# A change to a kernel

A Trainium2 kernel in Tile for eight cores. Each change is traced through the code before it is run; then its result is given, and at the end why.

## The inputs

From the reference program:

~~~python
D_MODEL = 1024
BATCH = 1
SEQ = 256
DEPTH = 1
MEM_LEN = 256
MOBA_HEADS = D_MODEL // 128
MOBA_HEAD_DIM = 64
MOBA_WIDTH = MOBA_HEADS * MOBA_HEAD_DIM
MOBA_BLOCK = 256
MOBA_TOPK = 3
MOBA_Q_CHUNK = 32
GLA_HEADS = 4
GLA_VAL_DIM = (D_MODEL // 2) // GLA_HEADS
GLA_KEY_DIM = GLA_VAL_DIM // 2
GLA_K_WIDTH = GLA_HEADS * GLA_KEY_DIM
GLA_V_WIDTH = GLA_HEADS * GLA_VAL_DIM
GLA_GATE_RANK = 16
GLA_GATE_TEMP = 16.0
GLA_CHUNK = 64
MIX_WIDTH = MOBA_WIDTH + GLA_V_WIDTH
IN_SPLITS = (MOBA_WIDTH, MOBA_WIDTH, MOBA_WIDTH, GLA_K_WIDTH, GLA_K_WIDTH, GLA_V_WIDTH, GLA_V_WIDTH, GLA_GATE_RANK)
IN_WIDTH = 3 * MOBA_WIDTH + 2 * GLA_K_WIDTH + 2 * GLA_V_WIDTH + GLA_GATE_RANK
XATTN_HEADS = 4
XATTN_HEAD_DIM = D_MODEL // XATTN_HEADS
D_FF = 4 * D_MODEL
LN_EPS = 1e-5
RMS_EPS = 1e-6
DEEPNORM_ALPHA = (2.0 * DEPTH) ** 0.25
DEEPNORM_BETA = (8.0 * DEPTH) ** -0.25
kernel_name = "hymba_moba_gla_deepnorm_layer"
_drawn_inputs = setup_float32
def setup_float32(seed: int = 0) -> dict:
    key = jax.random.key(0)
    ks = jax.random.split(key, 32)
    f32 = jnp.float32
    def nrm(k, shape, fan_in, gain=1.0):
        return jax.random.normal(k, shape, f32) * (gain * fan_in ** -0.5)
    L = DEPTH
    b = DEEPNORM_BETA
    in_gains = (1.0, 1.0, b, 1.0, 1.0, b, 1.0, 1.0)
    pieces = [nrm(ks[10 + i], (L, D_MODEL, w), D_MODEL, g) for i, (w, g) in enumerate(zip(IN_SPLITS, in_gains))]
    w_in = jnp.concatenate(pieces, axis=-1)
    xkv = jnp.concatenate([nrm(ks[20], (L, D_MODEL, D_MODEL), D_MODEL), nrm(ks[21], (L, D_MODEL, D_MODEL), D_MODEL, b)], axis=-1)
    return {
        "x": jax.random.normal(ks[0], (BATCH, SEQ, D_MODEL), f32),
        "mem": jax.random.normal(ks[1], (BATCH, MEM_LEN, D_MODEL), f32),
        "w_in": w_in,
        "w_gate_up": nrm(ks[2], (L, GLA_GATE_RANK, GLA_K_WIDTH), GLA_GATE_RANK),
        "b_gate": 0.1 * jax.random.normal(ks[3], (L, GLA_K_WIDTH), f32),
        "gla_norm_g": 1.0 + 0.02 * jax.random.normal(ks[4], (L, GLA_VAL_DIM), f32),
        "w_mix_o": nrm(ks[5], (L, MIX_WIDTH, D_MODEL), MIX_WIDTH, b),
        "ln1_g": 1.0 + 0.02 * jax.random.normal(ks[6], (L, D_MODEL), f32),
        "ln1_b": 0.02 * jax.random.normal(ks[7], (L, D_MODEL), f32),
        "w_xq": nrm(ks[8], (L, D_MODEL, D_MODEL), D_MODEL),
        "w_xkv": xkv,
        "w_xo": nrm(ks[9], (L, D_MODEL, D_MODEL), D_MODEL, b),
        "ln2_g": 1.0 + 0.02 * jax.random.normal(ks[22], (L, D_MODEL), f32),
        "ln2_b": 0.02 * jax.random.normal(ks[23], (L, D_MODEL), f32),
        "w_ff1": nrm(ks[24], (L, D_MODEL, D_FF), D_MODEL, b),
        "w_ff2": nrm(ks[25], (L, D_FF, D_MODEL), D_FF, b),
        "ln3_g": 1.0 + 0.02 * jax.random.normal(ks[26], (L, D_MODEL), f32),
        "ln3_b": 0.02 * jax.random.normal(ks[27], (L, D_MODEL), f32),
    }
def setup_float32(seed=0):
    import zlib
    import numpy as np
    out = dict(_drawn_inputs(seed))
    spreads = {}
    factors = {'w_gate_up': 2.839,
     'b_gate': 7.089,
     'gla_norm_g': 25.296,
     'ln1_g': 2.716,
     'ln1_b': 2.861,
     'ln2_g': 7.664,
     'ln2_b': 7.863,
     'ln3_g': 7.821,
     'ln3_b': 8.73}
    for name, (base, spread) in spreads.items():
        noise = np.random.default_rng([zlib.crc32(name.encode()), seed]).standard_normal(out[name].shape)
        drawn = base * np.exp(spread * noise) if base else spread * noise
        out[name] = __import__('jax').numpy.asarray(drawn.astype(out[name].dtype))
    for name, factor in factors.items():
        out[name] = (out[name] * factor).astype(out[name].dtype)
    return out
def setup_inputs():
    return {k: jnp.asarray(v).astype(jnp.bfloat16) for k, v in setup_float32(0).items()}
~~~

## The kernel

This version passes the check below.

~~~python
import ml_dtypes
import numpy as np
import concourse.bass as bass
import concourse.tile as tile
from concourse import mybir
BF = mybir.dt.bfloat16
F32 = mybir.dt.float32
AF = mybir.ActivationFunctionType
OP = mybir.AluOpType
AX = mybir.AxisListType
ET = mybir.EngineType
CORES = ("core_a", "core_b", "hbm")
PAIRS = ("core_a", "core_b")
ALPHA = 2.0 ** 0.25
LN_EPS = 1e-5
RMS_EPS = 1e-6
def input_shard_spec():
    return {
        "w_gate_up": (None, None, PAIRS),
        "b_gate": (None, PAIRS),
        "w_mix_o": (None, None, CORES),
        "w_xq": (None, None, PAIRS),
        "w_xo": (None, PAIRS, None),
        "w_ff1": (None, None, CORES),
        "w_ff2": (None, CORES, None),
    }
def _consts():
    bf = ml_dtypes.bfloat16
    p = np.arange(128)
    c = np.zeros((128, 260), np.float32)
    c[:, 0:128] = (p[None, :] >= p[:, None]) & (p[None, :] // 64 == p[:, None] // 64)
    c[:, 128:256] = (p[None, :] // 64 == p[:, None] // 64) / 128.0
    c[:, 256] = 1.0 / 1024
    c[:, 259] = 1.0 / 1024
    d = np.zeros((128, 1408), np.float32)
    for g in range(4):
        for q in range(4):
            for r4 in range(4):
                d[4 * g + r4 : 128 : 16, 32 * (4 * g + q) + 2 * (4 * r4 + q)] = 1
    for r in range(16):
        for k in range(8):
            d[16 * k + r, 512 + 128 * (k % 2) + 2 * (4 * r + k // 2)] = 1
    for r in range(16):
        d[r, 768 + 8 * r : 776 + 8 * r] = 1
    for i in range(2):
        for q in range(4):
            d[4 * i + q, 896 + 128 * i + 2 * q : 1024 + 128 * i : 8] = 1
    f = np.zeros((128, 130), np.float32)
    for r in range(8):
        f[2 * r, 0] = 1
        f[2 * r + 1, 1] = 1
        d[2 * r, 1152:1280] = 1
        d[2 * r + 1, 1280:1408] = 1
    f[:, 2:130] = (p[:, None] // 8 == p[None, :] // 8) / 4.0
    al = np.zeros((8, 128, 384), np.float32)
    for h in range(8):
        slope = 2.0 ** (-8.0 * (h + 1) / 8)
        for ti, (off, n) in enumerate(((0, 128), (128, 256))):
            e = (ti * 128 + p)[:, None] - np.arange(n)[None, :]
            al[h, :, off : off + n] = np.where(e >= 0, -slope * e, -1e30)
    return c.astype(bf), d.astype(bf), f, al.astype(bf)
def kernel(tc, ins, outs):
    nc = tc.nc
    G = [list(range(8))]
    pid = nc.partition_id()
    hh = pid // 2
    half = pid % 2
    cb, cd, cf, cal = _consts()
    tcb, tcd = nc.inline_tensor(cb, name="cbf"), nc.inline_tensor(cd, name="cbf2")
    tcf, tal = nc.inline_tensor(cf, name="cf32"), nc.inline_tensor(cal, name="calibi")
    V, A, P, T, SY = nc.vector, nc.scalar, nc.gpsimd, nc.tensor, nc.sync
    L, H = slice(0, 64), slice(64, 128)
    with (
        tc.sbuf_pool(name="sb", bufs=1) as sb,
        tc.psum_pool(name="pp", bufs=7) as pp,
        tc.psum_pool(name="pf", bufs=1) as pf,
    ):
        def S(name, shape, dt=BF):
            return sb.tile(shape, dt, name=name, tag=name)
        def ps(name):
            return pp.tile([128, 512], F32, name=name, tag="ps")
        def psb(name):
            return pp.tile([128, 1024], BF, name=name, tag="ps")
        def mm(out, lhsT, rhs, start=True, stop=True):
            T.matmul(out, lhsT, rhs, start=start, stop=stop)
        mixall = S("mixall", [128, 8, 256])
        v1all = S("v1all", [128, 8, 256])
        st1all = S("st1all", [16, 256], F32)
        attall = S("attall", [128, 8, 128])
        v2all = [S("v2all%d" % a, [128, 8, 128]) for a in range(2)]
        st2all = S("st2all", [16, 256], F32)
        ffall = [S("ffall%d" % a, [128, 1024]) for a in range(2)]
        x2all = S("x2all", [128, 2, 130])
        outall = [S("outall%d" % a, [128, 8, 256]) for a in range(2)]
        FILL = S("FILL", [128, 1])
        V.memset(FILL[:], 0.0)
        C = S("C", [128, 260])
        X = S("X", [128, 2, 1024])
        WI = S("WI", [128, 8, 608])
        P.memset(WI[:, :, 592:608], 0.0)
        WG = S("WG", [128, 64])
        P.memset(WG[:], 0.0)
        I = S("I", [128, 128])
        P.memset(I[:], 1.0)
        P.affine_select(I[:], I[:], [[-1, 128]], OP.is_equal, 0.0, base=0, channel_multiplier=1)
        I = I[:]
        ASD = S("ASD", [128, 2, 128])
        ASL = S("ASL", [128, 128])
        P.memset(ASD[:], 0.0)
        CE = S("CE", [128, 4], F32)
        P.memset(CE[:, 3:4], 60.0)
        P.memset(CE[:, 2:3], float(np.log(LN_EPS)))
        P.memset(CE[:, 0:1], LN_EPS / ALPHA**2)
        P.memset(CE[:, 1:2], RMS_EPS)
        EPS, REPS, LOGEPS, SIXTY = (CE[:, i : i + 1] for i in range(4))
        fb = pf.tile([128, 512], F32, name="fb", tag="fb")
        def fill(n):
            for _ in range(n):
                mm(fb[:], FILL[:].to_broadcast([128, 128]), FILL[:].to_broadcast([128, 512]))
        def after(d, earlier):
            tc.add_manual_dep(
                d.ins,
                earlier.ins.name,
                mybir.DependencyInfo(mybir.DependencyClass.Sync, mybir.DependencyReason.DATA),
                reason="keep the rings free for the exchange",
            )
        shared = [mixall, v1all, st1all, attall, *v2all, st2all, *ffall, x2all, *outall]
        with (
            tc.manual_schedule(engines={ET.PE, ET.DVE, ET.Activation, ET.SP}),
            tc.collective(replica_groups=G, shared_outs=[t[:] for t in shared], sems=14) as cc,
        ):
            sems = list(cc.sems)
            def bcast(out, in_, **kw):
                s = sems.pop(0)
                inc = cc.remote_dma_broadcast_einops(out, in_, remote_sem=s, **kw)
                trig = cc.last_trigger
                cc.wait_inc(s, inc, acquire=[out])
                return trig
            x = ins["x"][:][0].rearrange("(t p) c -> p t c", p=128)
            w_in = ins["w_in"][:][0].rearrange("(k p) f -> p k f", p=128)
            SY.dma_start(out=X[:, 0, 0:512], in_=x[:, 0, 0:512])
            A.dma_start(out=X[:, 0, 512:1024], in_=x[:, 0, 512:1024])
            SY.dma_start(out=X[:, 1, :], in_=x[:, 1, :])
            def wi(dst, n, src, eng=SY):
                eng.dma_start(out=WI[:, :, dst : dst + n], in_=w_in[:, :, bass.ds(src, n)])
            wi(576, 16, 3072, A)
            A.preload_act_table_set("natural_log_exp_and_others")
            wi(0, 64, pid * 64)
            wi(64, 64, 512 + pid * 64)
            for g in range(4):
                A.dma_start(out=WG[32 * g : 32 * g + 16], in_=ins["w_gate_up"][:][0])
            BG = S("BG", [128, 1])
            for p in (L, H):
                A.dma_start(out=BG[p, :], in_=ins["b_gate"][:].rearrange("o f -> f o"))
            wi(128, 64, 1536 + hh * 64)
            wi(192, 64, 1792 + hh * 64)
            AL = S("AL", [128, 384])
            SY.dma_start(out=AL[:], in_=tal[bass.ds(pid, 1)].rearrange("o p f -> (o p) f"))
            wi(448, 64, 2048 + (pid + 1 - 2 * half) * 64)
            wi(512, 64, 2048 + pid * 64)
            wi(320, 64, 2560 + pid * 64)
            wi(384, 64, 1024 + pid * 64)
            SY.dma_start(out=C[:], in_=tcb[:])
            GN = S("GN", [128, 1])
            for p in (L, H):
                SY.dma_start(out=GN[p, :], in_=ins["gla_norm_g"][:][:, bass.ds(half * 64, 64)].rearrange("o f -> f o"))
            MEM = S("MEM", [128, 2, 1024])
            SY.dma_start(out=MEM[:], in_=ins["mem"][:][0].rearrange("(t p) c -> p t c", p=128))
            VR = S("VR", [32, 128])
            for i, n in enumerate(("ln1_g", "ln1_b", "ln2_g", "ln2_b")):
                SY.dma_start(out=VR[8 * i : 8 * i + 8], in_=ins[n][:].rearrange("o (k f) -> (o k) f", k=8))
            WM = S("WM", [128, 8, 128])
            wm = ins["w_mix_o"][:][0]
            SY.dma_start(out=WM[L], in_=wm[0:512].rearrange("(k p) f -> p k f", p=64))
            SY.dma_start(out=WM[H], in_=wm[512:1024].rearrange("(k p) f -> p k f", p=64))
            xkv = ins["w_xkv"][:][0].rearrange("(k p) f -> p k f", p=128)
            wq = ins["w_xq"][:][0].rearrange("(k p) f -> p k f", p=128)
            WQ = S("WQ", [128, 8, 256])
            WK = S("WK", [128, 8, 256])
            WV = S("WV", [128, 8, 256])
            SY.dma_start(out=WK[:], in_=xkv[:, :, bass.ds(hh * 256, 256)])
            F = S("F", [16, 2], F32)
            FB = S("FB", [16, 256])
            E0, E1 = C[:, 256:258], C[:, 258:260]
            TRI = C[:, 0:128].bitcast(mybir.dt.uint16).rearrange("p (u t) -> p u t", u=2)
            SEL2, SELM, SELE, SEL2B = F[:, 0:2], FB[:, 0:128], FB[:, 128:256], FB[:, 0:256:128]
            def flip(dst, src, r, g, copy):
                t = psb("flip")
                for i in range(4):
                    k = 4 * g + i
                    T.transpose(t[:, i * 128 : i * 128 + 128], src[:, r, k * 128 : k * 128 + 128], I)
                return lambda: copy(
                    dst[:, 4 * g : 4 * g + 4, r * 128 : r * 128 + 128], t[:, 0:512].rearrange("p (k r) -> p k r", k=4)
                )
            fill(5)
            XT = S("XT", [128, 8, 256])
            for r in range(2):
                for g in range(2):
                    flip(XT, X, r, g, A.copy if g > r else V.tensor_copy)()
            gp = ps("gp")
            for k in range(8):
                g = slice(32 * (k % 4), 32 * (k % 4) + 32)
                mm(gp[g, 0:256], WI[:, k, 576:608], XT[:, k, :], start=k < 4, stop=k >= 4)
            BGF = S("BGF", [128, 1], F32)
            V.tensor_copy(BGF[:], BG[:])
            GLR = S("GLR", [128, 256])
            A.copy(GLR[:], gp[:, 0:256])
            mq = ps("mq")
            def moba(ks):
                for k in ks:
                    mm(mq[:, 0:256], WI[:, k, 0:128], XT[:, k, :], start=k == 0, stop=k == 7)
            def halves(name, lo):
                t = ps(name)
                for k in range(8):
                    for b, p in enumerate((L, H)):
                        mm(t[p, 0:128], WI[:, k, lo : lo + 64], XT[:, k, 128 * b : 128 * b + 128], start=k == 0, stop=k == 7)
                return t
            moba(range(5))
            zp = ps("zp")
            mm(zp[L, 0:128], WG[:], GLR[:, 0:128])
            mm(zp[H, 0:128], WG[:], GLR[:, 128:256])
            moba(range(5, 8))
            gq = halves("gq", 128)
            gk = halves("gk", 192)
            QK = S("QK", [64, 2, 256])
            ZA = S("ZA", [128, 128], F32)
            ZM = S("ZM", [128, 128], F32)
            A.activation(ZA[:], zp[:, 0:128], AF.Abs, bias=BGF[:])
            V.tensor_scalar(ZM[:], zp[:, 0:128], BGF[:], 0.0, OP.add, OP.min)
            V.tensor_scalar(QK[:, 0], mq[L, 0:256], 0.125, None, OP.mult)
            V.tensor_copy(QK[:, 1], mq[H, 0:256])
            ZE = S("ZE", [128, 128], F32)
            A.activation(ZE[:], ZA[:], AF.Exp, scale=-1.0)
            ZL = S("ZL", [128, 128], F32)
            A.activation(ZL[:], ZE[:], AF.Ln, bias=1.0)
            B = S("B", [128, 128], F32)
            V.tensor_tensor_scan(B[:], ZM[:], ZL[:], 0.0, OP.add, OP.subtract)
            sp = ps("sp")
            mm(sp[:, 0:128], I, AL[:, 0:128], stop=False)
            mm(sp[:, 128:384], I, AL[:, 128:384], start=False, stop=False)
            mm(sp[:, 0:128], QK[:, 0, 0:128], QK[:, 1, 0:128], start=False, stop=False)
            mm(sp[:, 128:384], QK[:, 0, 128:256], QK[:, 1, :], start=False)
            D = S("D", [128, 128], F32)
            D2 = S("D2", [128, 256], F32)
            ch = lambda a: a.rearrange("p (c t) -> p c t", c=2)
            V.tensor_tensor(ch(D[:]), ch(B[:]), ch(B[:])[:, :, 31:32].to_broadcast([128, 2, 64]), OP.subtract)
            P.tensor_scalar(D2[:, 0:64], B[:, 64:128], B[:, 63:64], None, OP.subtract)
            P.tensor_scalar(D2[:, 64:128], B[:, 0:64], B[:, 63:64], -1.0, OP.subtract, OP.mult)
            P.tensor_copy(D2[H, 128:256], B[H])
            V.tensor_scalar(D[:], D[:], 1280.0, -1280.0, OP.min, OP.max)
            V.tensor_scalar(D2[L, 128:256], B[L], B[L, 127:128], -1.0, OP.subtract, OP.mult)
            EX = S("EX", [128, 2, 128], F32)
            E2 = S("E2", [128, 256], F32)
            A.activation(EX[:, 0], D[:], AF.Exp, scale=1.0 / 16)
            A.activation(EX[:, 1], D[:], AF.Exp, scale=-1.0 / 16)
            A.activation(E2[:], D2[:], AF.Exp, scale=1.0 / 16)
            NM = [S("NM%d" % i, [128, 1], F32) for i in range(2)]
            SM = [S("SM%d" % i, [128, 1], F32) for i in range(2)]
            RS = [S("RS%d" % i, [128, 1], F32) for i in range(2)]
            PE_ = [S("PE_%d" % i, [128, 128 + 128 * i]) for i in range(2)]
            PN = S("PN", [128, 384])
            parts = ((0, 128), (128, 256))
            VV = S("VV", [128, 2, 128])
            VA = S("VA", [128, 2, 64])
            for i, (o, n) in enumerate(parts):
                V.tensor_reduce(NM[i][:], sp[:, o : o + n], AX.X, OP.max, negate=True)
            def weights(i):
                o, n = parts[i]
                A.activation(PE_[i][:], sp[:, o : o + n], AF.Exp, bias=NM[i][:], accum_out=SM[i][:])
            def normed(i):
                o, n = parts[i]
                V.reciprocal(RS[i][:], SM[i][:])
                V.tensor_scalar(PN[:, o : o + n], PE_[i][:], RS[i][:], 1.0 / ALPHA, OP.mult, OP.mult)
            QD = S("QD", [128, 2, 128])
            V.scalar_tensor_tensor(QD[:, 0], gq[:, 0:128], 0.125, EX[:, 0], OP.mult, OP.mult)
            V.tensor_tensor(QD[:, 1], gk[:, 0:128], EX[:, 1], OP.mult)
            Q2 = S("Q2", [128, 2, 64])
            Q3 = S("Q3", [64, 2, 128])
            V.scalar_tensor_tensor(Q2[:, 0], gq[:, 64:128], 0.125, E2[:, 0:64], OP.mult, OP.mult)
            V.tensor_tensor(Q2[:, 1], gk[:, 0:64], E2[:, 64:128], OP.mult)
            V.scalar_tensor_tensor(Q3[:, 0], gq[H, 0:128], 0.125, E2[H, 128:256], OP.mult, OP.mult)
            V.tensor_tensor(Q3[:, 1], gk[L, 0:128], E2[L, 128:256], OP.mult)
            pr = lambda a: a.rearrange("p (i t) -> p i t", i=2)
            vg = ps("vg")
            def vgla(r):
                for k in range(8):
                    mm(vg[:, r * 128 : r * 128 + 128], XT[:, k, r * 128 : r * 128 + 128], WI[:, k, 448:576], start=k == 0, stop=k == 7)
            va = {}
            def vmoba(r):
                if r == 0:
                    va[0] = ps("va")
                for k in range(8):
                    mm(va[0][:, r * 64 : r * 64 + 64], XT[:, k, r * 128 : r * 128 + 128], WI[:, k, 384:448], start=k == 0, stop=k == 7)
            GNF = S("GNF", [128, 1], F32)
            RC = S("RC", [128, 128], F32)
            SG = S("SG", [128, 128], F32)
            rp = ps("rp")
            def gate(ks):
                for k in ks:
                    for b, p in enumerate((L, H)):
                        mm(rp[p, 0:128], WI[:, k, 320:384], XT[:, k, 128 * b : 128 * b + 128], start=k == 0, stop=k == 7)
            vgla(0)
            vgla(1)
            gate(range(8))
            ad, al = [ps("ad%d" % b) for b in range(2)], ps("al")
            for b, p in enumerate((L, H)):
                for u in range(2):
                    c = slice(64 * u, 64 * u + 64)
                    mm(ad[b][c, 0:64], QD[p, 1, c], QD[p, 0, c])
            near = [ad[b][0:64, 64:128] for b in range(2)]
            for b, p in enumerate((L, H)):
                mm(near[b], Q2[p, 1], Q2[p, 0])
            mm(al[:, 0:128], Q3[:, 1], Q3[:, 0])
            weights(0)
            weights(1)
            A.copy(VV[:], vg[:, 0:256].rearrange("p (r e) -> p r e", r=2))
            A.activation(RC[:], rp[:, 0:128], AF.Relu, bias=SIXTY)
            A.copy(ASL[:], al[:, 0:128])
            A.activation(RC[:], RC[:], AF.Exp, scale=-1.0, bias=SIXTY)
            for b in range(2):
                V.copy_predicated(
                    ASD[:, b].rearrange("p (u t) -> p u t", u=2), TRI, ad[b][:, 0:64].unsqueeze(1).to_broadcast([128, 2, 64])
                )
            for b in range(2):
                V.tensor_copy(ASD[0:64, b, 64:128], near[b])
            op_ = ps("op")
            for j in range(2):
                e, c = slice(64 - 64 * j, 128 - 64 * j), slice(128 * j, 128 * j + 128)
                mm(op_[L, c], VV[:, 0, e], ASD[:, 0])
                mm(op_[H, c], VV[:, 0, e], ASL[:], stop=False)
                mm(op_[H, c], VV[:, 1, e], ASD[:, 1], start=False)
            OSQ = S("OSQ", [128, 256])
            A.activation(OSQ[:], op_[:, 0:256], AF.Square)
            A.activation(RC[:], RC[:], AF.Ln, bias=1.0)
            V.tensor_scalar(GNF[:], GN[:], 1.0 / ALPHA, None, OP.mult)
            normed(0)
            normed(1)
            pt = psb("pt")
            for i in range(3):
                T.transpose(pt[:, i * 128 : i * 128 + 128], PN[:, i * 128 : i * 128 + 128], I)
            mp = ps("mp")
            for j in range(2):
                mm(mp[:, 0:128], C[:, 128:256], OSQ[:, 128 * j : 128 * j + 128], start=j == 0, stop=j == 1)
            va = ps("va")
            for r in range(2):
                for k in range(8):
                    mm(va[:, r * 64 : r * 64 + 64], XT[:, k, r * 128 : r * 128 + 128], WI[:, k, 384:448], start=k == 0, stop=k == 7)
            PT = S("PT", [128, 384])
            V.tensor_copy(PT[:], pt[:, 0:384])
            A.activation(RC[:], RC[:], AF.Exp, scale=-1.0)
            V.scalar_tensor_tensor(SG[:], rp[:, 0:128], GNF[:], RC[:], OP.mult, OP.mult)
            RO = S("RO", [128, 128], F32)
            V.tensor_tensor(RO[:], op_[:, 0:128], SG[:], OP.mult)
            LM = S("LM", [128, 128], F32)
            A.activation(LM[:], mp[:, 0:128], AF.Ln, bias=REPS)
            A.copy(VA[:], va[:, 0:128].rearrange("p (r e) -> p r e", r=2))
            A.activation(LM[:], LM[:], AF.Exp, scale=-0.5)
            MT = S("MT", [128, 8, 256])
            flips = [flip(MT, MEM, 0, g, V.tensor_copy) for g in range(2)]
            MIX = S("MIX", [64, 256])
            MIG = S("MIG", [128, 128])
            mo = ps("mo")
            mm(mo[L, 0:256], VA[:, 0], PT[:, 0:256], stop=False)
            mm(mo[L, 128:256], VA[:, 1], PT[:, 256:384], start=False)
            flips += [flip(MT, MEM, 1, g, A.copy) for g in range(2)]
            i_mix = V.tensor_tensor(MIG[:], RO[:], LM[:], OP.mult)
            for b, p in enumerate((L, H)):
                bcast(mixall[H, :, 128 * b : 128 * b + 128], MIG[p], repeat="R p f -> S p R f")
            A.copy(MIX[:], mo[L, 0:256])
            bcast(mixall[L], MIX[:], repeat="R p f -> S p R f")
            wv = xkv[:, :, bass.ds(1024 + hh * 256, 256)]
            after(SY.dma_start(out=WQ[:], in_=wq), i_mix)
            SY.dma_start(out=WV[:, 0:4], in_=wv[:, 0:4])
            SY.dma_start(out=F[:], in_=tcf[0:16, 0:2])
            SY.dma_start(out=FB[:], in_=tcd[0:16, 1152:1408])
            C2 = S("C2", [128, 28, 32])
            CS = S("CS", [8, 256])
            RV = S("RV", [8, 256])
            G2R = S("G2R", [128, 2, 128])
            BQ = S("BQ", [128, 128], F32)
            WO = S("WO", [128, 2, 1024])
            wo = ins["w_xo"][:][0].rearrange("(k p) f -> p k f", p=128)
            W1 = S("W1", [128, 8, 512])
            w1 = ins["w_ff1"][:][0].rearrange("(k p) f -> p k f", p=128)
            W2 = S("W2", [128, 4, 1024])
            w2 = ins["w_ff2"][:][0].rearrange("(k p) f -> p k f", p=128)
            for f in flips:
                f()
            vp_ = psb("vecs")
            T.transpose(vp_[:, 0:32], VR[:], I[0:32, 0:32])
            VC = S("VC", [128, 32])
            V.tensor_copy(VC[:], vp_[:, 0:32])
            VF = S("VF", [128, 3], F32)
            V.tensor_copy(VF[:].unsqueeze(2), VC[:, 0:24].rearrange("p (i k) -> p i k", k=8)[:, :, bass.ds(pid, 1)])
            GB1 = S("GB1", [128, 8, 2])
            GB2 = S("GB2", [128, 8, 2])
            for i, t in enumerate((GB1, GB2)):
                V.tensor_scalar(t[:, :, 0], VC[:, 16 * i : 16 * i + 8], -1.0, None, OP.mult)
                V.tensor_copy(t[:, :, 1], VC[:, 16 * i + 8 : 16 * i + 16])
            KT = S("KT", [128, 2, 256])
            VM = S("VM", [128, 2, 256])
            def keys(d):
                t = ps("kt")
                for k in range(8):
                    mm(t[:, 0:256], WK[:, k, d * 128 : d * 128 + 128], MT[:, k, :], start=k == 0, stop=k == 7)
                A.mul(KT[:, d], t[:, 0:256], 1.0 / 16)
            vm = {}
            def values(m, ks=range(8)):
                if ks[0] == 0:
                    vm[m] = ps("vm")
                for k in ks:
                    mm(vm[m][:, 0:256], MT[:, k, m * 128 : m * 128 + 128], WV[:, k, :], start=k == 0, stop=k == 7)
                if ks[-1] == 7:
                    A.copy(VM[:, m], vm[m][:, 0:256])
            keys(0)
            y1 = ps("y1")
            mm(y1[:, 0:256], I, XT[:, bass.ds(pid, 1), :].rearrange("p o r -> p (o r)"), stop=False)
            for k in range(8):
                mm(y1[:, 0:256], WM[:, k, :], mixall[:, k, :], start=False, stop=k == 7)
            V1 = S("V1", [128, 256])
            A.mul(V1[:], y1[:, 0:256], VF[:, 0:1])
            bcast(v1all[:], V1[:], repeat="R p f -> S p R f")
            def sums(name, sq, yb):
                t = ps(name + "p")
                mm(t[0:2, 0:256], E1, sq[:], stop=False)
                mm(t[0:2, 0:256], E0, yb[:], start=False)
                st = S(name, [2, 256], F32)
                return st, V.tensor_copy(st[:], t[0:2, 0:256])
            sq1, yb1 = S("sq1", [128, 256]), S("yb1", [128, 256])
            A.activation(sq1[:], y1[:, 0:256], AF.Square)
            V.tensor_copy(yb1[:], y1[:, 0:256])
            keys(1)
            gb = ps("gb")
            for d in range(2):
                for k in range(8):
                    mm(gb[:, 2 * d : 2 * d + 2], WQ[:, k, d * 128 : d * 128 + 128], GB1[:, k, :], start=k == 0, stop=k == 7)
            BQC = S("BQC", [128, 4])
            V.tensor_copy(BQC[:], gb[:, 0:4])
            st1, i_st1 = sums("st1", sq1, yb1)
            bcast(st1all[:], st1[:], repeat="R p f -> S (R p) f")
            after(SY.dma_start(out=WV[:, 4:8], in_=wv[:, 4:8]), i_st1)
            SY.dma_start(out=WO[:], in_=wo)
            SY.dma_start(out=W1[:], in_=w1)
            SY.dma_start(out=C2[:], in_=tcd[:, 0:896].rearrange("p (i m) -> p i m", i=28))
            SY.dma_start(out=CS[:], in_=tcd[0:8, 896:1152])
            for i, n in enumerate(("ln3_g", "ln3_b")):
                SY.dma_start(out=RV[4 * i : 4 * i + 4], in_=ins[n][:].rearrange("o (q f) -> (o q) f", q=4))
            for i, n in enumerate(("ln2_g", "ln2_b")):
                SY.dma_start(out=G2R[:, i, :], in_=ins[n][:][:, bass.ds(pid * 128, 128)].to_broadcast([128, 128]))
            SY.dma_start(out=BQ[:], in_=tcf[:, 2:130])
            ba = ps("ba")
            for i in range(2):
                for d in range(2):
                    lhsT = BQC[:, 2 * d + i : 2 * d + i + 1].to_broadcast([128, 128])
                    mm(ba[:, 256 * i : 256 * i + 256], lhsT, KT[:, d], start=d == 0, stop=d == 1)
            BA = S("BA", [128, 2, 256], F32)
            A.copy(BA[:], ba[:].rearrange("p (i m) -> p i m", i=2))
            mine = bass.ds(half * 128, 128)
            qp = [ps("qp%d" % d) for d in range(2)]
            QT = S("QT", [128, 2, 128])
            def query(d):
                for k in range(8):
                    mm(qp[d][:, 0:128], WQ[:, k, d * 128 : d * 128 + 128], v1all[:, k, mine], start=k == 0, stop=k == 7)
                (A.copy if d == 0 else V.tensor_copy)(QT[:, d], qp[d][:, 0:128])
            values(0, range(4))
            query(0)
            query(1)
            ST1H = S("ST1H", [16, 128], F32)
            P.tensor_copy(ST1H[:], st1all[:, mine])
            def split(st, eng):
                hi, lo = S("STH", [16, 256]), S("STL", [16, 256])
                eng.tensor_copy(hi[:], st[:])
                eng.tensor_tensor(lo[:], st[:], hi[:], OP.subtract)
                return hi, lo
            STH, STL = split(st1all, P)
            rt = ps("rs1p")
            mm(rt[:, 0:2], ST1H[:], SEL2)
            rs1 = S("rs1", [128, 4], F32)
            V.tensor_copy(rs1[:, 0:1], rt[:, 0:1])
            V.scalar_tensor_tensor(rs1[:, 2:3], rs1[:, 0:1], rs1[:, 0:1], rt[:, 1:2], OP.mult, OP.subtract, reverse1=True)
            query(1)
            A.activation(rs1[:, 2:3], rs1[:, 2:3], AF.Ln, bias=EPS)
            A.activation(rs1[:, 2:3], rs1[:, 2:3], AF.Exp, scale=-0.5)
            xs = ps("xs")
            for d in range(2):
                mm(xs[:, 0:256], QT[:, d], KT[:, d], start=d == 0, stop=d == 1)
            mbm, mbe = ps("mbm"), ps("mbe")
            values(0, range(4, 8))
            for t, sel in ((mbm, SELM), (mbe, SELE)):
                mm(t[:, 0:256], sel, STH[:], stop=False)
                mm(t[:, 0:256], sel, STL[:], start=False)
            XA = S("XA", [128, 256], F32)
            XB = S("XB", [128, 256], F32)
            XS = S("XS", [128, 256], F32)
            XW = S("XW", [128, 256], F32)
            V.scalar_tensor_tensor(XW[:], BA[:, 0], rs1[:, 0:1], xs[:, 0:256], OP.mult, OP.add)
            V.scalar_tensor_tensor(XS[:], XW[:], rs1[:, 2:3], BA[:, 1], OP.mult, OP.add)
            XM = S("XM", [128, 1], F32)
            XR = S("XR", [128, 1], F32)
            V.tensor_reduce(XM[:], XS[:], AX.X, OP.max, negate=True)
            XP = S("XP", [128, 256])
            A.activation(XP[:], XS[:], AF.Exp, bias=XM[:], accum_out=XR[:])
            values(1)
            A.copy(XA[:], mbm[:, 0:256])
            A.activation(XB[:], XA[:], AF.Square)
            V.reciprocal(XR[:], XR[:])
            V.tensor_scalar(XP[:], XP[:], XR[:], 1.0 / ALPHA, OP.mult, OP.mult)
            xpt = psb("xpt")
            for m in range(2):
                T.transpose(xpt[:, m * 128 : m * 128 + 128], XP[:, m * 128 : m * 128 + 128], I)
            fill(2)
            XPT = S("XPT", [128, 2, 128])
            V.tensor_copy(XPT[:], xpt[:, 0:256].rearrange("p (m r) -> p m r", m=2))
            V.tensor_tensor(XB[:], mbe[:, 0:256], XB[:], OP.subtract)
            xo = ps("xo")
            for d in range(2):
                for m in range(2):
                    mm(xo[:, d * 128 : d * 128 + 128], VM[:, m, d * 128 : d * 128 + 128], XPT[:, m], start=m == 0, stop=m == 1)
            fill(2)
            XO = S("XO", [128, 2, 128])
            V.tensor_copy(XO[:], xo[:, 0:256].rearrange("p (d r) -> p d r", d=2))
            V.tensor_tensor(XA[:], y1[:, 0:256], XA[:], OP.subtract)
            A.activation(XB[:], XB[:], AF.Ln, bias=EPS)
            A.activation(XB[:], XB[:], AF.Exp, scale=-0.5)
            X1 = S("X1", [128, 256])
            ATT = S("ATT", [128, 8, 128])
            for j in range(4):
                t = ps("aop")
                for i in range(2):
                    f = 2 * j + i
                    for d in range(2):
                        mm(t[:, i * 128 : i * 128 + 128], WO[:, d, f * 128 : f * 128 + 128], XO[:, d], start=d == 0, stop=d == 1)
                i_att = (V.tensor_copy if j % 2 == 0 else A.copy)(ATT[:, 2 * j : 2 * j + 2, :], t[:, 0:256].rearrange("p (i r) -> p i r", i=2))
            bcast(attall[:], ATT[:], rearrange="R p S f -> S p R f")
            after(SY.dma_start(out=W2[:, 0:2], in_=w2[:, 0:2]), i_att)
            V.tensor_tensor(XA[:], XA[:], XB[:], OP.mult)
            V.tensor_scalar(X1[:], XA[:], VF[:, 0:1], VF[:, 1:2], OP.mult, OP.add)
            gw = ps("gw")
            for f in range(4):
                for k in range(8):
                    mm(gw[:, 2 * f : 2 * f + 2], W1[:, k, f * 128 : f * 128 + 128], GB2[:, k, :], start=k == 0, stop=k == 7)
            GWC = S("GWC", [128, 8])
            A.copy(GWC[:], gw[:, 0:8])
            gwt = psb("gwt")
            for f in range(4):
                T.transpose(gwt[0:2, f * 128 : f * 128 + 128], GWC[:, 2 * f : 2 * f + 2], I)
            GW = S("GW", [2, 512])
            A.copy(GW[:], gwt[0:2, 0:512])
            y2 = [ps("y2%d" % a) for a in range(2)]
            V2 = S("V2", [128, 256])
            hs_ = [slice(0, 128), slice(128, 256)]
            for a in range(2):
                mm(y2[a][:, 0:128], I, X1[:, hs_[a]], stop=False)
            fill(1)
            for a in range(2):
                for h in range(4):
                    mm(y2[a][:, 0:128], I, attall[:, 2 * h + a, :], start=False, stop=h == 3)
            for a in range(2):
                if a == 0:
                    A.mul(V2[:, hs_[a]], y2[a][:, 0:128], VF[:, 2:3])
                else:
                    V.tensor_scalar(V2[:, hs_[a]], y2[a][:, 0:128], VF[:, 2:3], None, OP.mult)
                bcast(v2all[a][:], V2[:, hs_[a]], repeat="R p f -> S p R f")
            t = ps("rows")
            for i in range(2):
                mm(t[:, 256 * i : 256 * i + 256], CS[:, 128 * i : 128 * i + 128], RV[:])
            sq2, yb2 = S("sq2", [128, 256]), S("yb2", [128, 256])
            for a in range(2):
                A.activation(sq2[:, hs_[a]], y2[a][:, 0:128], AF.Square)
                V.tensor_copy(yb2[:, hs_[a]], y2[a][:, 0:128])
            st2, i_st2 = sums("st2", sq2, yb2)
            after(SY.dma_start(out=W2[:, 2:4], in_=w2[:, 2:4]), i_st2)
            bcast(st2all[:], st2[:], repeat="R p f -> S (R p) f")
            G2A = S("G2A", [128, 2, 128])
            V.tensor_scalar(G2A[:], G2R[:], ALPHA, None, OP.mult)
            STH, STL = split(st2all, V)
            MSR = S("MSR", [2, 256])
            u0 = ps("u0")
            u1 = [ps("u1%d" % j) for j in range(2)]
            HS = [S("HS%d" % a, [128, 4, 128]) for a in range(2)]
            def u_at(f, a):
                return u0[:, f * 128 : f * 128 + 128] if a == 0 else u1[f // 2][:, f % 2 * 128 : f % 2 * 128 + 128]
            def ff1(a, f):
                for k in range(8):
                    first = k == 0 and (f == 0 or (a == 1 and f == 2))
                    mm(u_at(f, a), W1[:, k, f * 128 : f * 128 + 128], v2all[a][:, k, :], start=first, stop=False)
            def correct(a, f):
                mm(u_at(f, a), GW[:, f * 128 : f * 128 + 128], MSR[:, hs_[a]], start=False, stop=f == 3 or (a == 1 and f == 1))
            def square(a, j):
                ur = S("ur%d%d" % (a, j), [128, 2, 128])
                src = u0[:, 256 * j : 256 * j + 256] if a == 0 else u1[j][:, 0:256]
                A.activation(ur[:], src.rearrange("p (f r) -> p f r", f=2), AF.Relu)
                V.tensor_tensor(HS[a][:, 2 * j : 2 * j + 2], ur[:], ur[:], OP.mult)
            PART = [S("PART%d" % a, [128, 1024]) for a in range(2)]
            f2 = {}
            def ff2(a, n, fs, at=0, w=256):
                if fs[0] == 0:
                    f2[a, n, at] = ps("f2")
                t = f2[a, n, at]
                cs = slice(256 * n + at, 256 * n + at + w)
                for f in fs:
                    mm(t[:, 0:w], HS[a][:, f], W2[:, f, cs], start=f == 0, stop=f == 3)
                if fs[-1] == 3:
                    (V.tensor_copy if a == 1 and (n % 2 == 0 or at) else A.copy)(PART[a][:, cs], t[:, 0:w])
            ROWS = S("ROWS", [128, 2, 256])
            A.copy(ROWS[:], t[:].rearrange("p (i f) -> p i f", i=2))
            fill(2)
            y2t = psb("y2t")
            for a in range(2):
                T.transpose(y2t[:, hs_[a]], yb2[:, hs_[a]], I)
            for f in range(3):
                ff1(0, f)
            m2 = ps("m2")
            for a in range(2):
                for t in (STH, STL):
                    mm(m2[:, 2 * a : 2 * a + 2], t[:, hs_[a]], SEL2B, start=a == 0 and t is STH, stop=a == 1 and t is STL)
            s2 = S("s2", [128, 2, 4], F32)
            sb2 = S("sb2", [128, 2, 2])
            V.tensor_copy(s2[:, :, 0:2], m2[:, 0:4].rearrange("p (a m) -> p a m", a=2))
            V.tensor_tensor(s2[:, :, 2], s2[:, :, 0], s2[:, :, 0], OP.mult)
            V.tensor_tensor(s2[:, :, 2], s2[:, :, 1], s2[:, :, 2], OP.subtract)
            V.tensor_scalar(s2[:, :, 2], s2[:, :, 2], LN_EPS / ALPHA**2, None, OP.add)
            A.activation(s2[:, :, 3], s2[:, :, 2], AF.Ln)
            A.activation(s2[:, :, 3], s2[:, :, 3], AF.Exp, scale=0.5)
            V.tensor_copy(sb2[:, :, 0], s2[:, :, 0])
            V.tensor_copy(sb2[:, :, 1], s2[:, :, 3])
            ff1(0, 3)
            ff1(1, 0)
            ff1(1, 1)
            msp = psb("msp")
            for a in range(2):
                T.transpose(msp[0:2, hs_[a]], sb2[:, a], I)
            V.tensor_copy(MSR[:], msp[0:2, 0:256])
            X2 = S("X2", [128, 2, 130])
            XC = S("XC", [128, 2, 128], F32)
            P.memset(X2[:, :, 128:129], 0.0)
            def residual_rows(a):
                V.scalar_tensor_tensor(X2[:, a, 129:130], s2[:, a, 2:3], LN_EPS, s2[:, a, 2:3], OP.mult, OP.mult)
                V.tensor_scalar(XC[:, a], y2t[:, hs_[a]], s2[:, a, 0:1], s2[:, a, 3:4], OP.subtract, OP.mult)
                V.tensor_tensor(XC[:, a], XC[:, a], G2A[:, 0], OP.mult)
                V.scalar_tensor_tensor(X2[:, a, 0:128], G2A[:, 1], s2[:, a, 2:3], XC[:, a], OP.mult, OP.add)
            residual_rows(0)
            residual_rows(1)
            bcast(x2all[:], X2[:], rearrange="R (S r) a f -> S (R r) a f")
            ff1(1, 2)
            for f in range(4):
                correct(0, f)
            square(0, 0)
            square(0, 1)
            ff1(1, 3)
            for f in range(4):
                correct(1, f)
            square(1, 0)
            square(1, 1)
            for n in range(4):
                ff2(0, n, range(4))
            bcast(ffall[0][:], PART[0][:], rearrange="R (S p) f -> S (R p) f")
            for n in range(3):
                ff2(1, n, range(4))
            ff2(1, 3, range(4), 0, 128)
            ff2(1, 3, range(4), 128, 128)
            bcast(ffall[1][:], PART[1][:], rearrange="R (S p) f -> S (R p) f")
            Y3 = [S("Y3%d" % a, [128, 256], F32) for a in range(2)]
            Z3 = [S("Z3%d" % a, [128, 256]) for a in range(2)]
            BS = [S("BS%d" % a, [128, 8], F32) for a in range(2)]
            f3 = [S("f3%d" % a, [128, 6], F32) for a in range(2)]
            C3 = C2[:].rearrange("p i m -> p (i m)")
            y3 = [ps("y3%d" % a) for a in range(2)]
            cp = [ps("cp%d" % a) for a in range(2)]
            def residual(a):
                for kk in range(2):
                    mm(
                        y3[a][:, 128 * kk : 128 * kk + 128],
                        C3[:, 512 + 128 * kk : 640 + 128 * kk],
                        x2all[:, a, 0:128],
                        start=kk == 0,
                        stop=False,
                    )
                mm(cp[a][:, 0:2], C3[:, 768:896], x2all[:, a, 128:130], stop=False)
            def total(a):
                for q in range(4):
                    for g in range(4):
                        mm(
                            y3[a][32 * g : 32 * g + 32, 0:256],
                            C2[:, 4 * g + q, :],
                            ffall[a][:, 256 * q : 256 * q + 256],
                            start=False,
                            stop=q == 3,
                        )
                V.bn_stats(BS[a][:, 0:6], y3[a][:, 0:256])
                V.bn_aggr(BS[a][:, 6:8], BS[a][:, 0:6])
                V.scalar_tensor_tensor(BS[a][:, 7:8], BS[a][:, 6:7], BS[a][:, 6:7], BS[a][:, 7:8], OP.mult, OP.add)
            def moments(a):
                mm(cp[a][:, 0:2], BQ[:], BS[a][:, 6:8], start=False)
                V.tensor_scalar(f3[a][:, 0:1], cp[a][:, 0:1], cp[a][:, 0:1], cp[a][:, 1:2], OP.mult, OP.subtract)
                A.activation(f3[a][:, 1:2], f3[a][:, 0:1], AF.Ln, scale=-1.0)
                A.activation(f3[a][:, 2:3], f3[a][:, 1:2], AF.Exp, scale=-0.5)
            def centre(a):
                V.scalar_tensor_tensor(Y3[a][:], y3[a][:, 0:256], cp[a][:, 0:1], ROWS[:, 0], OP.subtract, OP.mult)
            def scale(a):
                V.scalar_tensor_tensor(Z3[a][:], Y3[a][:], f3[a][:, 2:3], ROWS[:, 1], OP.mult, OP.add)
                bcast(outall[a][0::2], Z3[a][0::2], repeat="R p f -> S p R f")
            residual(0)
            total(0)
            residual(1)
            moments(0)
            centre(0)
            total(1)
            scale(0)
            moments(1)
            centre(1)
            scale(1)
            o = outs[0][:][0].rearrange("(a R r) (q f) -> a (r q) R f", a=2, R=8, q=4)
            for a in range(2):
                SY.dma_start(out=o[a], in_=outall[a][0::2])
~~~

## The check

Each version is built for the chip and then run in the instruction-level simulator with its race detector on. The run must end, and the outputs must be finite and agree with the reference within bounds. A version can fail by a data race, a semaphore race, a deadlock, NaN or inf, wrong values, a read of memory that it has not written, or a refusal by the build. The simulator fills memory that was never written with NaN and refuses most reads of bytes that still belong to an earlier tile. Tile gives a tile its slot at its first write; tiles of one tag take their slots in the order in which the code first writes them, while other ready work may be reordered; a deadlock over slots is found when the kernel is built.

## Change 1, to the kernel above

~~~diff
--- before.py
+++ after.py
@@ -147,11 +147,11 @@
             A.preload_act_table_set("natural_log_exp_and_others")
             wi(0, 64, pid * 64)
             wi(64, 64, 512 + pid * 64)
-            for g in range(4):
-                A.dma_start(out=WG[32 * g : 32 * g + 16], in_=ins["w_gate_up"][:][0])
+            SY.dma_start(out=WG[0:16], in_=ins["w_gate_up"][:][0])
+            for g in range(1, 4):
+                P.tensor_copy(WG[32 * g : 32 * g + 16], WG[0:16])
             BG = S("BG", [128, 1])
-            for p in (L, H):
-                A.dma_start(out=BG[p, :], in_=ins["b_gate"][:].rearrange("o f -> f o"))
+            A.dma_start(out=BG[L, :], in_=ins["b_gate"][:].rearrange("o f -> f o"))
             wi(128, 64, 1536 + hh * 64)
             wi(192, 64, 1792 + hh * 64)
             AL = S("AL", [128, 384])
@@ -162,8 +162,7 @@
             wi(384, 64, 1024 + pid * 64)
             SY.dma_start(out=C[:], in_=tcb[:])
             GN = S("GN", [128, 1])
-            for p in (L, H):
-                SY.dma_start(out=GN[p, :], in_=ins["gla_norm_g"][:][:, bass.ds(half * 64, 64)].rearrange("o f -> f o"))
+            SY.dma_start(out=GN[H, :], in_=ins["gla_norm_g"][:][:, bass.ds(half * 64, 64)].rearrange("o f -> f o"))
             MEM = S("MEM", [128, 2, 1024])
             SY.dma_start(out=MEM[:], in_=ins["mem"][:][0].rearrange("(t p) c -> p t c", p=128))
             VR = S("VR", [32, 128])
@@ -202,7 +201,8 @@
                 g = slice(32 * (k % 4), 32 * (k % 4) + 32)
                 mm(gp[g, 0:256], WI[:, k, 576:608], XT[:, k, :], start=k < 4, stop=k >= 4)
             BGF = S("BGF", [128, 1], F32)
-            V.tensor_copy(BGF[:], BG[:])
+            for p in (L, H):
+                V.tensor_copy(BGF[p], BG[L])
             GLR = S("GLR", [128, 256])
             A.copy(GLR[:], gp[:, 0:256])
             mq = ps("mq")
@@ -332,7 +332,8 @@
             OSQ = S("OSQ", [128, 256])
             A.activation(OSQ[:], op_[:, 0:256], AF.Square)
             A.activation(RC[:], RC[:], AF.Ln, bias=1.0)
-            V.tensor_scalar(GNF[:], GN[:], 1.0 / ALPHA, None, OP.mult)
+            for p in (L, H):
+                V.tensor_scalar(GNF[p], GN[H], 1.0 / ALPHA, None, OP.mult)
             normed(0)
             normed(1)
             pt = psb("pt")
@@ -478,7 +479,6 @@
             rs1 = S("rs1", [128, 4], F32)
             V.tensor_copy(rs1[:, 0:1], rt[:, 0:1])
             V.scalar_tensor_tensor(rs1[:, 2:3], rs1[:, 0:1], rs1[:, 0:1], rt[:, 1:2], OP.mult, OP.subtract, reverse1=True)
-            query(1)
             A.activation(rs1[:, 2:3], rs1[:, 2:3], AF.Ln, bias=EPS)
             A.activation(rs1[:, 2:3], rs1[:, 2:3], AF.Exp, scale=-0.5)
             xs = ps("xs")
~~~

### Trace

1. The hunks, in order.
   - Hunk 1a: four ACT-queue DMAs into `WG` (rows 0, 32, 64, 96, 16 rows each) become one SP-queue DMA into `WG[0:16]` and three `P.tensor_copy` calls into `WG[32g:32g+16]`, g = 1..3.
   - Hunk 1b: `BG` gets only its L half, rows 0-63, by DMA.
   - Hunk 2: `GN` gets only its H half, rows 64-127.
   - Hunk 3: `BGF` is filled by two VectorE copies, both from `BG[L]`.
   - Hunk 4: `GNF` is filled by two `V.tensor_scalar` calls, both from `GN[H]`.
   - Hunk 5: the second `query(1)` is removed; it touches `qp[1]` (PSUM tag `ps`) and `QT[:, 1]`.

2. `WG` bytes. `P.memset(WG[:], 0.0)` covers 128 rows by 64 columns of bf16. The DMA then writes rows 0-15 with `w_gate_up`, whose shard is 16 by 64: `GLA_K_WIDTH` is 256, and PAIRS splits it over the four core pairs. For g = 1 the copy writes rows 32-47, for g = 2 rows 64-79, for g = 3 rows 96-111. Rows 16-31, 48-63, 80-95 and 112-127 stay zero. This is the same image as the four DMAs gave. The readers are `mm(zp[L, 0:128], WG[:], GLR[:, 0:128])` and `mm(zp[H, 0:128], WG[:], GLR[:, 128:256])`; their four row groups sum the four partial k sums that `gp[g]` keeps on rows 32(k % 4). The values are unchanged.

3. Is the GpSimd operand legal? Both sides are SBUF, both bf16, both [16, 64]; the starts are 0 in and 32, 64 or 96 out. PSUM is not touched, so the rule that GpSimd has no PSUM access is not engaged. A move between partition ranges is the new element: the other Pool copies keep input and output rows equal, for example `P.tensor_copy(D2[H, 128:256], B[H])`. The Trainium skill's GPSIMD page assigns each core 16 partitions for ordinary compute, and does not state a rule on input and output starting in different quadrants. Every start is a multiple of 32 and the 16 rows stay inside a quadrant. Nothing printed refuses it, but this remains the least documented access of the change.

4. Can the copies read `WG[0:16]` before the DMA lands, or can the matmul read before the copies end? Each access is on a Tile tile: DMA write, Pool read, Pool write, PE read. Tile records read-after-write and write-after-write from these and emits the waits, and manual scheduling here names only PE, DVE, Activation and SP, so Pool instructions are scheduled by Tile. The memset of rows 32-111 precedes the copies on the same engine. The skill's GPSIMD page warns that consecutive Pool instructions are no barrier between Q7 cores; here a full-row memset is followed by copies that overlap its rows. The copies also wait on the DMA, and that DMA itself waits on the memset through the write-after-write on rows 0-15. The DMA can start only when the memset has completed on all its cores, so the copies come after it transitively. The three copies write disjoint rows and read rows that none of them writes. Closed by that chain.

5. Could the Pool waiting on this DMA lock anything? The DMA stands on SP after `wi(64, 64, ...)` and needs only the `WG` memset. Work ahead of it on SP loads inputs into `X` and `WI`. The first later Pool compute in the code is `P.tensor_scalar(D2[:, 0:64], ...)`, which itself depends on `B`, hence on `zp`, hence on `WG`. The edges run one way: memset, DMA, copies, `zp`, `B`, `D2`. No cycle appears.

6. `BG`. Writer: the DMA to `BG[L, :]`, 64 rows by 1, from `b_gate` sharded to 64 elements. Readers: only `V.tensor_copy(BGF[p], BG[L])`. Trip p = L writes rows 0-63 from rows 0-63; trip p = H writes rows 64-127 from rows 0-63. `BG[H]` is unwritten and nothing reads it now. `BGF` is complete before `A.activation(ZA[:], ..., bias=BGF[:])` and `V.tensor_scalar(ZM[:], ..., BGF[:], ...)`. Starts 0 and 64 are quadrant starts, and the copy has one input, so the VectorE hang condition, which needs two SBUF tensor inputs, does not arise. The later scalar reads start at 0.

7. `GN`. Writer: rows 64-127 by DMA. Is any read of `GN[L]` left? The only `GN` read printed is `V.tensor_scalar(GNF[p], GN[H], 1.0 / ALPHA, None, OP.mult)`. Trip L reads rows 64-127 and writes rows 0-63; trip H stays on rows 64-127. The old code loaded the same 64 gains, `half * 64` onward, into both halves, so the two halves of `GNF` agree as before. The scalar is an immediate. `GNF` is read whole afterwards in the `SG` line. Complete.

8. The removed `query(1)`. Before, the sequence was `values(0, range(4))`, `query(0)`, `query(1)`, then, after the `rs1` lines, `query(1)` again. Each call runs k = 0..7 into `qp[1][:, 0:128]`, with start at k = 0 and stop at k = 7, from the same `WQ` and `v1all[:, k, mine]`, and copies to `QT[:, 1]` on VectorE. The second call recomputed identical bytes. Does the surviving call still come before the reader? `query(1)` precedes `xs`, whose d = 1 matmul reads `QT[:, 1]`; the VectorE copy to PE edge is tracked by Tile.

9. Slots and banks after that removal. `qp = [ps("qp0"), ps("qp1")]` is first written in the first `query` calls, as before; the order of first writes of tag `ps` does not move. The last access of `qp[1]` is now earlier, so its slot among the 7 is released earlier. `rs1p`, `xs`, `mbm` and `mbe` can only find slots sooner. The half-open group in `vm[0]` lies in another tile, thus another bank, so the starts in `qp` do not clear its bits. No wait other than those around the duplicate copy leaves with it.

10. Queues and the exchange. The SP queue gains one small DMA and loses one; ACT loses five. `after(...)` references `i_mix`, `i_st1`, `i_att` and `i_st2`, all still defined. The `sems` pops number as before, since no `bcast` changed.

11. Weighing. No fault follows from any hunk. The riskiest access is the Pool copy from rows 0-15 to rows 32g; its ordering is closed by the memset, DMA, copy chain of step 4, and its start partitions are all quadrant starts. The residual doubt is a builder rule on that shift, which no printed line shows. The forecast is that the version runs with unchanged values.

Verdict before the run: it passes the check (chance of passing: 90 in 100).

### Result

The version passed the check.

## Why change 1 passed

A near version read memory that it had not written, or went out of bounds:

~~~text
concourse.bass_interp.WorkerFailure: Worker process crashed during simulation: 1 (exit code 1), 2 (exit code 1), 3 (exit code 1), 4 (exit code 1), 5 (exit code 1), 6 (exit code 1), 7 (exit code 1), 8 (exit code 1)
Worker 1 raised ValueError: WG_128: access pattern [[2048, 4], [1, 1024]] at element offset 0, with 2-byte elements, spans bytes [0, 2048) of each partition, counted from the tensor's first byte there, but the tensor's bytes there are [0, 128). On trn2 a run past the end does not wrap into the next partition: it lands on whatever is allocated after the tensor in the same one. Keep the access inside the tensor, or allocate one tensor that covers the whole range
[cut]
~~~

From that version to this one:

~~~diff
--- before.py
+++ after.py
@@ -148,10 +148,9 @@
             wi(0, 64, pid * 64)
             wi(64, 64, 512 + pid * 64)
-            SY.dma_start(
-                out=WG[:].rearrange("(g r) f -> g r f", g=4)[:, 0:16], in_=ins["w_gate_up"][:].to_broadcast([4, 16, 64])
-            )
+            SY.dma_start(out=WG[0:16], in_=ins["w_gate_up"][:][0])
+            for g in range(1, 4):
+                P.tensor_copy(WG[32 * g : 32 * g + 16], WG[0:16])
             BG = S("BG", [128, 1])
-            for p in (L, H):
-                A.dma_start(out=BG[p, :], in_=ins["b_gate"][:].rearrange("o f -> f o"))
+            A.dma_start(out=BG[L, :], in_=ins["b_gate"][:].rearrange("o f -> f o"))
             wi(128, 64, 1536 + hh * 64)
             wi(192, 64, 1792 + hh * 64)
@@ -164,6 +163,5 @@
             SY.dma_start(out=C[:], in_=tcb[:])
             GN = S("GN", [128, 1])
-            for p in (L, H):
-                SY.dma_start(out=GN[p, :], in_=ins["gla_norm_g"][:][:, bass.ds(half * 64, 64)].rearrange("o f -> f o"))
+            SY.dma_start(out=GN[H, :], in_=ins["gla_norm_g"][:][:, bass.ds(half * 64, 64)].rearrange("o f -> f o"))
             MEM = S("MEM", [128, 2, 1024])
             SY.dma_start(out=MEM[:], in_=ins["mem"][:][0].rearrange("(t p) c -> p t c", p=128))
@@ -204,5 +202,6 @@
                 mm(gp[g, 0:256], WI[:, k, 576:608], XT[:, k, :], start=k < 4, stop=k >= 4)
             BGF = S("BGF", [128, 1], F32)
-            V.tensor_copy(BGF[:], BG[:])
+            for p in (L, H):
+                V.tensor_copy(BGF[p], BG[L])
             GLR = S("GLR", [128, 256])
             A.copy(GLR[:], gp[:, 0:256])
@@ -334,5 +333,6 @@
             A.activation(OSQ[:], op_[:, 0:256], AF.Square)
             A.activation(RC[:], RC[:], AF.Ln, bias=1.0)
-            V.tensor_scalar(GNF[:], GN[:], 1.0 / ALPHA, None, OP.mult)
+            for p in (L, H):
+                V.tensor_scalar(GNF[p], GN[H], 1.0 / ALPHA, None, OP.mult)
             normed(0)
             normed(1)
~~~

The place most likely to break is the replication of `w_gate_up` into four row groups of `WG`. The passing version reaches all 16 rows of each group through dim 0, one instruction per group: `SY.dma_start(out=WG[0:16], ...)`, then `P.tensor_copy(WG[32 * g : 32 * g + 16], WG[0:16])`.

The near version used one DMA into `WG[:].rearrange("(g r) f -> g r f", g=4)[:, 0:16]`. A row holds 64 elements, so 32 rows give the step 2048 and 16 rows the run 1024: the message's `[[2048, 4], [1, 1024]]`. Only dim 0 selects partitions. The later run of 1024 two-byte elements stays inside each partition and spans 2048 bytes, where `WG` has 128. The message states this rule, and the skill's SBUF and DMA pages state it too.

The copies bring a hazard of their own. Pool cores are counted from the operand's start, so a copy into rows 32-47 runs on another core than the memset of those rows. The new DMA overwrites rows 0-15 that the memset wrote, so it waits for the whole memset, and each copy waits for the DMA. `GNF` and `BGF` are filled for both halves from the one loaded half.

The trace in hindsight. The forecast was right. Steps 2 and 4 decided it: the row image of `WG` through dim 0, and the chain memset, DMA, copies. Step 3 left open whether the build takes a Pool copy from rows 0-15 to rows 32, 64 and 96, for want of a printed rule; the run settles that for the builder and the simulator, while the chip is not run. Step 8 recounts correctly: both `query(1)` calls read the same `WQ` and `v1all`, and the first still precedes `xs`. Step 10's counts hold: ACT goes from six of these DMAs to one, and SP gains one and loses one.

To carry over. When one DMA that fills several partition groups is split or merged, check that every row of each group is reached through dim 0 of the SBUF access pattern; in the near version dim 0 stepped only from group to group, and the rows inside a group stood in a later dim. Where Pool copies replace the DMAs, find the wait that separates them from an earlier Pool memset of the same rows.
